# PSUM scratch banks and self-ordering of the Vector-engine modulation dot products beside the layer-0 FFN units

A Trainium2 kernel in raw Bass, reviewed for correctness before it was run.

## The reference

~~~python
import math
import jax
import jax.numpy as jnp
from jax import lax
import numpy as np
D_MODEL = 1024
BATCH = 1
SEQ = 256
DEPTH = 2
GRID_W = 64
CTX_LEN = 256
HEAD_DIM = 64
BRANCH_WIDTH = D_MODEL // 2
N_BRANCH = 4
DIFF_HEADS = BRANCH_WIDTH // (2 * HEAD_DIM)
NA_HEADS = BRANCH_WIDTH // HEAD_DIM
NA_KH = 8
NA_KW = 16
GQA_Q_HEADS = BRANCH_WIDTH // HEAD_DIM
GQA_KV_HEADS = 2
SWA_Q_HEADS = BRANCH_WIDTH // HEAD_DIM
SWA_KV_HEADS = 2
SWA_WINDOW = 128
Q_BLOCK = 128
D_FF = ((8 * D_MODEL // 3 + 255) // 256) * 256
FFN_RES_WEIGHT = 0.5
ROPE_THETA = 10000.0
NORM_EPS = 1e-6
N_MOD = 9
kernel_name = "hybrid_gated_branch_dit_block"
def _segments():
    widths = [
        ("a_q", DIFF_HEADS * 2 * HEAD_DIM), ("a_k", DIFF_HEADS * 2 * HEAD_DIM), ("a_v", DIFF_HEADS * 2 * HEAD_DIM),
        ("b_q", NA_HEADS * HEAD_DIM), ("b_k", NA_HEADS * HEAD_DIM), ("b_v", NA_HEADS * HEAD_DIM),
        ("c_q", GQA_Q_HEADS * HEAD_DIM), ("c_k", GQA_KV_HEADS * HEAD_DIM), ("c_v", GQA_KV_HEADS * HEAD_DIM),
        ("d_q", SWA_Q_HEADS * HEAD_DIM), ("d_k", SWA_KV_HEADS * HEAD_DIM), ("d_v", SWA_KV_HEADS * HEAD_DIM),
    ] + [("gate%d" % i, D_MODEL) for i in range(N_BRANCH)]
    seg, off = {}, 0
    for name, w in widths:
        seg[name] = (off, off + w)
        off += w
    return seg, off
def rms_norm(x, g):
    xf = x.astype(jnp.float32)
    y = xf * lax.rsqrt(jnp.mean(jnp.square(xf), axis=-1, keepdims=True) + NORM_EPS)
    return (y * g.astype(jnp.float32)).astype(x.dtype)
def swiglu(u, wg, wu, wd):
    return (jax.nn.silu(u @ wg) * (u @ wu)) @ wd
def rope_2d_tables(n_tok):
    t = jnp.arange(n_tok, dtype=jnp.int32)
    row = (t // GRID_W).astype(jnp.float32)
    col = (t % GRID_W).astype(jnp.float32)
    n_freq = HEAD_DIM // 4
    inv_freq = ROPE_THETA ** (-jnp.arange(n_freq, dtype=jnp.float32) / n_freq)
    ang = jnp.stack([row[:, None] * inv_freq, col[:, None] * inv_freq], axis=1)
    return jnp.cos(ang), jnp.sin(ang)
def apply_rope_2d(x, cos, sin):
    xf = x.astype(jnp.float32).reshape(x.shape[:-1] + (2, 2, HEAD_DIM // 4))
    x1, x2 = xf[..., 0, :], xf[..., 1, :]
    out = jnp.stack([x1 * cos - x2 * sin, x2 * cos + x1 * sin], axis=-2)
    return out.reshape(x.shape).astype(x.dtype)
def _heads(t, n):
    b, s, _ = t.shape
    return t.reshape(b, s, n, -1).transpose(0, 2, 1, 3)
def _gqa_heads(t, n_kv):
    b, s, _ = t.shape
    return t.reshape(b, s, n_kv, -1, HEAD_DIM).transpose(0, 2, 3, 1, 4)
def _merge(t):
    b, h, s, d = t.shape
    return t.transpose(0, 2, 1, 3).reshape(b, s, h * d)
def _merge_gqa(t):
    b, n, g, s, d = t.shape
    return t.transpose(0, 3, 1, 2, 4).reshape(b, s, n * g * d)
def _diff_split(t):
    b, s, _ = t.shape
    t = t.reshape(b, s, DIFF_HEADS, 2, HEAD_DIM).transpose(3, 0, 2, 1, 4)
    return t[0], t[1]
def _to_blocks(t, axis):
    shp = t.shape
    t = t.reshape(shp[:axis] + (shp[axis] // Q_BLOCK, Q_BLOCK) + shp[axis + 1:])
    return jnp.moveaxis(t, axis, 0)
def _from_blocks(t, axis):
    t = jnp.moveaxis(t, 0, axis)
    shp = t.shape
    return t.reshape(shp[:axis] + (shp[axis] * shp[axis + 1],) + shp[axis + 2:])
def _diff_attend(q1, q2, k1, k2, v, lam):
    scale = HEAD_DIM ** -0.5
    s1 = jnp.einsum('bhqd,bhkd->bhqk', q1, k1).astype(jnp.float32) * scale
    s2 = jnp.einsum('bhqd,bhkd->bhqk', q2, k2).astype(jnp.float32) * scale
    a = jax.nn.softmax(s1, axis=-1) - lam * jax.nn.softmax(s2, axis=-1)
    return jnp.einsum('bhqk,bhkd->bhqd', a.astype(v.dtype), v)
def _mha(q, k, v):
    s = jnp.einsum('bhqd,bhkd->bhqk', q, k).astype(jnp.float32) * HEAD_DIM ** -0.5
    p = jax.nn.softmax(s, axis=-1).astype(v.dtype)
    return jnp.einsum('bhqk,bhkd->bhqd', p, v)
def _gqa_attend(q, k, v, sink_ng=None):
    s = jnp.einsum('bngqd,bnkd->bngqk', q, k).astype(jnp.float32) * HEAD_DIM ** -0.5
    if sink_ng is None:
        p = jax.nn.softmax(s, axis=-1)
    else:
        sk = jnp.broadcast_to(sink_ng[None, :, :, None, None], s.shape[:-1] + (1,))
        p = jax.nn.softmax(jnp.concatenate([s, sk], axis=-1), axis=-1)[..., :-1]
    return jnp.einsum('bngqk,bnkd->bngqd', p.astype(v.dtype), v)
def neighbourhood_attention(q, k, v, k_ctx, v_ctx, rel_bias):
    b, h, s, d = q.shape
    rows = s // GRID_W
    kh, kw = min(NA_KH, rows), min(NA_KW, GRID_W)
    scale = d ** -0.5
    qg = q.reshape(b, h, rows, GRID_W, d)
    kg = k.reshape(b, h, rows, GRID_W, d)
    vg = v.reshape(b, h, rows, GRID_W, d)
    r_idx = jnp.arange(rows, dtype=jnp.int32)
    row_start = jnp.clip(r_idx - kh // 2, 0, rows - kh)
    cq = jnp.arange(GRID_W, dtype=jnp.int32)
    col_idx = jnp.clip(cq - kw // 2, 0, GRID_W - kw)[:, None] + jnp.arange(kw, dtype=jnp.int32)
    col_bias_idx = col_idx - cq[:, None] + (NA_KW - 1)
    def one_row(args):
        q_row, r, r0 = args
        k_slab = lax.dynamic_slice_in_dim(kg, r0, kh, axis=2)
        v_slab = lax.dynamic_slice_in_dim(vg, r0, kh, axis=2)
        k_win = k_slab[:, :, :, col_idx]
        v_win = v_slab[:, :, :, col_idx]
        s_loc = jnp.einsum('bhqd,bhrqkd->bhqrk', q_row, k_win).astype(jnp.float32) * scale
        row_bias_idx = r0 + jnp.arange(kh, dtype=jnp.int32) - r + (NA_KH - 1)
        bias = rel_bias[:, row_bias_idx[None, :, None], col_bias_idx[:, None, :]]
        s_loc = (s_loc + bias.astype(jnp.float32)[None]).reshape(b, h, GRID_W, kh * kw)
        s_ctx = jnp.einsum('bhqd,bhcd->bhqc', q_row, k_ctx).astype(jnp.float32) * scale
        p = jax.nn.softmax(jnp.concatenate([s_loc, s_ctx], axis=-1), axis=-1).astype(v.dtype)
        p_loc = p[..., :kh * kw].reshape(b, h, GRID_W, kh, kw)
        return (jnp.einsum('bhqrk,bhrqkd->bhqd', p_loc, v_win)
                + jnp.einsum('bhqc,bhcd->bhqd', p[..., kh * kw:], v_ctx))
    out = lax.map(one_row, (jnp.moveaxis(qg, 2, 0), r_idx, row_start))
    return jnp.moveaxis(out, 0, 2).reshape(b, h, s, d)
def sliding_window_attention(q, k, v, k_ctx, v_ctx, sink_ng):
    b, n, g, s, d = q.shape
    nb = s // Q_BLOCK
    scale = d ** -0.5
    qb = q.reshape(b, n, g, nb, Q_BLOCK, d)
    def band(t):
        tp = jnp.pad(t.reshape(b, n, nb, Q_BLOCK, d), ((0, 0), (0, 0), (1, 1), (0, 0), (0, 0)))
        return jnp.concatenate([tp[:, :, :-2], tp[:, :, 1:-1], tp[:, :, 2:]], axis=3)
    kb, vb = band(k), band(v)
    qi = jnp.arange(Q_BLOCK, dtype=jnp.int32)
    kj = jnp.arange(3 * Q_BLOCK, dtype=jnp.int32)
    in_window = jnp.abs(kj[None, :] - Q_BLOCK - qi[:, None]) <= SWA_WINDOW
    kpos = (jnp.arange(nb, dtype=jnp.int32)[:, None] - 1) * Q_BLOCK + kj[None, :]
    mask = in_window[None] & ((kpos >= 0) & (kpos < s))[:, None, :]
    s_band = jnp.einsum('bngxqd,bnxkd->bngxqk', qb, kb).astype(jnp.float32) * scale
    s_band = jnp.where(mask, s_band, -jnp.inf)
    s_ctx = jnp.einsum('bngxqd,bncd->bngxqc', qb, k_ctx).astype(jnp.float32) * scale
    s_sink = jnp.broadcast_to(sink_ng[None, :, :, None, None, None], s_ctx.shape[:-1] + (1,))
    p = jax.nn.softmax(jnp.concatenate([s_band, s_ctx, s_sink], axis=-1), axis=-1).astype(v.dtype)
    nk, nc = 3 * Q_BLOCK, k_ctx.shape[2]
    o = (jnp.einsum('bngxqk,bnxkd->bngxqd', p[..., :nk], vb)
         + jnp.einsum('bngxqc,bncd->bngxqd', p[..., nk:nk + nc], v_ctx))
    return o.reshape(b, n, g, s, d)
def token_mixer(u_x, u_c, w_in, w_branch, w_out, diff_lambda, diff_subln, na_bias, qk_gain, sink,
                lam_init, cos, sin, need_ctx):
    seg, _ = _segments()
    def proj(u, name):
        a, bnd = seg[name]
        return u @ w_in[:, a:bnd]
    ys_x, ys_c = [], []
    dl = diff_lambda.astype(jnp.float32)
    lam = jnp.exp(jnp.sum(dl[0] * dl[1])) - jnp.exp(jnp.sum(dl[2] * dl[3])) + lam_init
    q1, q2 = _diff_split(proj(u_x, 'a_q'))
    k1, k2 = _diff_split(proj(u_x, 'a_k'))
    k1c, k2c = _diff_split(proj(u_c, 'a_k'))
    vac = _heads(proj(u_c, 'a_v'), DIFF_HEADS)
    q1, q2 = apply_rope_2d(q1, cos, sin), apply_rope_2d(q2, cos, sin)
    k1_all = jnp.concatenate([apply_rope_2d(k1, cos, sin), k1c], axis=2)
    k2_all = jnp.concatenate([apply_rope_2d(k2, cos, sin), k2c], axis=2)
    va_all = jnp.concatenate([_heads(proj(u_x, 'a_v'), DIFF_HEADS), vac], axis=2)
    o = lax.map(lambda qq: _diff_attend(qq[0], qq[1], k1_all, k2_all, va_all, lam),
                (_to_blocks(q1, 2), _to_blocks(q2, 2)))
    ys_x.append(_merge(rms_norm(_from_blocks(o, 2), diff_subln) * (1.0 - lam_init)))
    if need_ctx:
        q1c, q2c = _diff_split(proj(u_c, 'a_q'))
        oc = _diff_attend(q1c, q2c, k1c, k2c, vac, lam)
        ys_c.append(_merge(rms_norm(oc, diff_subln) * (1.0 - lam_init)))
    kbc = _heads(proj(u_c, 'b_k'), NA_HEADS)
    vbc = _heads(proj(u_c, 'b_v'), NA_HEADS)
    ob = neighbourhood_attention(_heads(proj(u_x, 'b_q'), NA_HEADS), _heads(proj(u_x, 'b_k'), NA_HEADS),
                                 _heads(proj(u_x, 'b_v'), NA_HEADS), kbc, vbc, na_bias)
    ys_x.append(_merge(ob))
    if need_ctx:
        ys_c.append(_merge(_mha(_heads(proj(u_c, 'b_q'), NA_HEADS), kbc, vbc)))
    qc_ = apply_rope_2d(rms_norm(_gqa_heads(proj(u_x, 'c_q'), GQA_KV_HEADS), qk_gain[0]), cos, sin)
    kc_ = apply_rope_2d(rms_norm(_heads(proj(u_x, 'c_k'), GQA_KV_HEADS), qk_gain[1]), cos, sin)
    kcc = rms_norm(_heads(proj(u_c, 'c_k'), GQA_KV_HEADS), qk_gain[1])
    vcc = _heads(proj(u_c, 'c_v'), GQA_KV_HEADS)
    kc_all = jnp.concatenate([kc_, kcc], axis=2)
    vc_all = jnp.concatenate([_heads(proj(u_x, 'c_v'), GQA_KV_HEADS), vcc], axis=2)
    oc_ = lax.map(lambda qb: _gqa_attend(qb, kc_all, vc_all), _to_blocks(qc_, 3))
    ys_x.append(_merge_gqa(_from_blocks(oc_, 3)))
    if need_ctx:
        qcc = rms_norm(_gqa_heads(proj(u_c, 'c_q'), GQA_KV_HEADS), qk_gain[0])
        ys_c.append(_merge_gqa(_gqa_attend(qcc, kcc, vcc)))
    sink_ng = sink.astype(jnp.float32).reshape(SWA_KV_HEADS, SWA_Q_HEADS // SWA_KV_HEADS)
    kdc = _heads(proj(u_c, 'd_k'), SWA_KV_HEADS)
    vdc = _heads(proj(u_c, 'd_v'), SWA_KV_HEADS)
    od = sliding_window_attention(
        apply_rope_2d(_gqa_heads(proj(u_x, 'd_q'), SWA_KV_HEADS), cos, sin),
        apply_rope_2d(_heads(proj(u_x, 'd_k'), SWA_KV_HEADS), cos, sin),
        _heads(proj(u_x, 'd_v'), SWA_KV_HEADS), kdc, vdc, sink_ng)
    ys_x.append(_merge_gqa(od))
    if need_ctx:
        ys_c.append(_merge_gqa(_gqa_attend(_gqa_heads(proj(u_c, 'd_q'), SWA_KV_HEADS), kdc, vdc, sink_ng)))
    def merge_branches(u, ys):
        acc = jax.nn.sigmoid(proj(u, 'gate0')) * (ys[0] @ w_branch[0])
        for i in range(1, N_BRANCH):
            acc = acc + jax.nn.sigmoid(proj(u, 'gate%d' % i)) * (ys[i] @ w_branch[i])
        return acc @ w_out
    y_x = merge_branches(u_x, ys_x)
    y_c = merge_branches(u_c, ys_c) if need_ctx else None
    return y_x, y_c
def _ffn_sublayer(h, mod, k, g_pre, g_post, wg, wu, wd):
    u = rms_norm(h, g_pre) * (1.0 + mod[:, :, 3 * k + 1]) + mod[:, :, 3 * k]
    return h + FFN_RES_WEIGHT * mod[:, :, 3 * k + 2] * rms_norm(swiglu(u, wg, wu, wd), g_post)
def setup_inputs(seed: int = 0) -> dict:
    key = jax.random.key(seed)
    ks = jax.random.split(key, 20)
    _, in_width = _segments()
    f32 = jnp.float32
    def w(k, shape, fan_in, mult=1.0):
        return jax.random.normal(k, shape, f32) * (mult * fan_in ** -0.5)
    def gain(k, shape):
        return 1.0 + 0.05 * jax.random.normal(k, shape, f32)
    return {
        "x": jax.random.normal(ks[0], (BATCH, SEQ, D_MODEL), f32),
        "c": jax.random.normal(ks[1], (BATCH, D_MODEL), f32),
        "ctx": jax.random.normal(ks[2], (BATCH, CTX_LEN, D_MODEL), f32),
        "c_ctx": jax.random.normal(ks[3], (D_MODEL,), f32),
        "w_mod": w(ks[4], (DEPTH, D_MODEL, N_MOD * D_MODEL), D_MODEL, 0.5),
        "b_mod": 0.02 * jax.random.normal(ks[5], (DEPTH, N_MOD * D_MODEL), f32),
        "norm_gain": gain(ks[6], (DEPTH, 6, D_MODEL)),
        "ffn_w_gate": w(ks[7], (DEPTH, 2, D_MODEL, D_FF), D_MODEL),
        "ffn_w_up": w(ks[8], (DEPTH, 2, D_MODEL, D_FF), D_MODEL),
        "ffn_w_down": w(ks[9], (DEPTH, 2, D_FF, D_MODEL), D_FF),
        "w_in": w(ks[10], (DEPTH, D_MODEL, in_width), D_MODEL),
        "w_branch": w(ks[11], (DEPTH, N_BRANCH, BRANCH_WIDTH, D_MODEL), BRANCH_WIDTH),
        "w_out": w(ks[12], (DEPTH, D_MODEL, D_MODEL), D_MODEL),
        "diff_lambda": 0.1 * jax.random.normal(ks[13], (DEPTH, 4, HEAD_DIM), f32),
        "diff_subln": gain(ks[14], (DEPTH, 2 * HEAD_DIM)),
        "na_bias": 0.1 * jax.random.normal(ks[15], (DEPTH, NA_HEADS, 2 * NA_KH - 1, 2 * NA_KW - 1), f32),
        "qk_norm": gain(ks[16], (DEPTH, 2, HEAD_DIM)),
        "sink": 0.5 * jax.random.normal(ks[17], (DEPTH, SWA_Q_HEADS), f32),
    }
def reference(x, c, ctx, c_ctx, w_mod, b_mod, norm_gain, ffn_w_gate, ffn_w_up, ffn_w_down, w_in, w_branch,
              w_out, diff_lambda, diff_subln, na_bias, qk_norm, sink):
    bsz, n_tok, d = x.shape
    cos, sin = rope_2d_tables(n_tok)
    h_x, h_c = x, ctx
    sc, scc = jax.nn.silu(c), jax.nn.silu(c_ctx)
    for l in range(DEPTH):
        last = l == DEPTH - 1
        lam_init = 0.8 - 0.6 * math.exp(-0.3 * l)
        mod_x = (sc @ w_mod[l] + b_mod[l]).reshape(bsz, 1, N_MOD, d)
        mod_c = (scc @ w_mod[l] + b_mod[l]).reshape(1, 1, N_MOD, d)
        g = norm_gain[l]
        h_x = _ffn_sublayer(h_x, mod_x, 0, g[0], g[1], ffn_w_gate[l, 0], ffn_w_up[l, 0], ffn_w_down[l, 0])
        h_c = _ffn_sublayer(h_c, mod_c, 0, g[0], g[1], ffn_w_gate[l, 0], ffn_w_up[l, 0], ffn_w_down[l, 0])
        u_x = rms_norm(h_x, g[2]) * (1.0 + mod_x[:, :, 4]) + mod_x[:, :, 3]
        u_c = rms_norm(h_c, g[2]) * (1.0 + mod_c[:, :, 4]) + mod_c[:, :, 3]
        y_x, y_c = token_mixer(u_x, u_c, w_in[l], w_branch[l], w_out[l], diff_lambda[l], diff_subln[l],
                               na_bias[l], qk_norm[l], sink[l], lam_init, cos, sin, not last)
        h_x = h_x + mod_x[:, :, 5] * rms_norm(y_x, g[3])
        h_x = _ffn_sublayer(h_x, mod_x, 2, g[4], g[5], ffn_w_gate[l, 1], ffn_w_up[l, 1], ffn_w_down[l, 1])
        if not last:
            h_c = h_c + mod_c[:, :, 5] * rms_norm(y_c, g[3])
            h_c = _ffn_sublayer(h_c, mod_c, 2, g[4], g[5], ffn_w_gate[l, 1], ffn_w_up[l, 1], ffn_w_down[l, 1])
    return h_x
_drawn_inputs = setup_inputs
def setup_inputs(seed=0):
    import zlib
    import numpy as np
    out = dict(_drawn_inputs(seed))
    spreads = {}
    factors = {'diff_lambda': 4.549,
     'diff_subln': 2.866,
     'na_bias': 32.311,
     'qk_norm': 8.0,
     'sink': 63.607}
    for name, (base, spread) in spreads.items():
        noise = np.random.default_rng([zlib.crc32(name.encode()), seed]).standard_normal(out[name].shape)
        drawn = base * np.exp(spread * noise) if base else spread * noise
        out[name] = jnp.asarray(drawn.astype(out[name].dtype))
    for name, factor in factors.items():
        out[name] = (out[name] * factor).astype(out[name].dtype)
    return out
~~~

## The kernel before

This version failed with a data race:

~~~text
RaceCondition: Single-core race (core 0)
WRITE(ps) without proper synchronization with prior op WRITE(ps) which is DVE instruction #36, but this WRITE is only synchronized with DVE instructions through #31.
Prior Instruction I-4970 : DVE TENSOR_TENSOR_REDUCE wait:S[mod_landed0]>=16 out=[dt.float32@ps_set+2048:[[4096, 128], [1, 1024]], dt.float32@mod_63_set+32:[[288, 128], [1, 1]]] in=[dt.float32@mod_raw0_72_set:[[1024, 128], [1, 1024]], dt.float32@c_all_82_set:[[2048, 128], [1, 1024]], dt.float32@smalls_62_set+48:[[1710, 128], [1, 1]], 1] isa_opcode=174 verify=True op_name=TENSOR_TENSOR_REDUCE rd1_en=True subdim=0 shape=CustomDveShape.TTSS imm2=0.0 row=1 perf_max=0 stateful=False 
Current Instruction I-4971 : DVE TENSOR_TENSOR_REDUCE out=[dt.float32@ps_set+2048:[[4096, 128], [1, 1024]], dt.float32@mod_63_set+33:[[288, 128], [1, 1]]] in=[dt.float32@mod_raw0_72_set:[[1024, 128], [1, 1024]], dt.float32@c_all_82_set+1024:[[2048, 128], [1, 1024]], dt.float32@smalls_62_set+49:[[1710, 128], [1, 1]], 1] isa_opcode=174 verify=True op_name=TENSOR_TENSOR_REDUCE rd1_en=True subdim=0 shape=CustomDveShape.TTSS imm2=0.0 row=1 perf_max=0 stateful=False 
~~~

Parts that the change does not touch are left out, as marked.

~~~python
import math
from contextlib import ExitStack
import numpy as np
import concourse.bass as bass
from concourse import mybir
F32 = mybir.dt.float32
F32R = mybir.dt.float32r
ALU = mybir.AluOpType
ACT = mybir.ActivationFunctionType
AX = mybir.AxisListType
P = 128
D = 1024
DEPTH = 2
S_X = 256
S_C = 256
S_ALL = S_X + S_C
GRID_W = 64
HD = 64
KT = D // P
BW = D // 2
BT = BW // P
FF = ((8 * D // 3 + 255) // 256) * 256
FT = FF // P
N_MOD = 9
MODT = N_MOD * KT
NA_KH, NA_KW = 8, 16
SWA_WINDOW = 128
EPS = 1e-6
SCALE = HD ** -0.5
MASKED = -1e30
LN_EXP_SET = 6
UNIT = 8 * P
SLOTS = 4
AHEAD = 2
HEAD = 4
DOWN_K = (6, 5, 6, 5)
MOD_GROUPS = DEPTH * N_MOD
MOD_UNITS = MOD_GROUPS * KT
MOD_SLOTS = 2
MOD_PAD = 32
MOD_COLS = D // 4
NA_SLOTS = 4
BRANCHES = "ABCD"
AHEAD_OF = {True: (5, 3, 3, 2), False: (6, 5, 6, 2)}
BEHIND_OF = (2, 1, 1, 1)
N_K = {"A": BT, "B": BT, "C": 1, "D": 1}
SMALL = {}
# ... lines 48 to 53 left out
SMALL_W = SMALL["lam"][0]
UP_ALONE = [(f, g) for f in range(2) for g in range(2)]
DOWN_ALONE = [(r, part) for r in range(2) for part in range(4)]
MOD_FIRST = 2
MOD_ORDER = [1, 0] + list(range(2, MOD_GROUPS))
# ... lines 59 to 68 left out
MODS_AFTER = mods_beside()
# ... lines 70 to 82 left out
STRETCHES = [("up0",), ("down0",), ("Aproj",) + tuple(b + kind for b in BRANCHES for kind in ("window", "mix")) + ("out",),
             ("up2",), ("down2",)]
class Signal:
    def __init__(self, sem, base):
        self.sem, self.base = sem, base
    def at(self, k):
        return self.base + k
class Signals:
    def __init__(self, nc, ctx):
        self.nc, self.ctx, self.sems, self.counts = nc, ctx, {}, {}
    def new(self, name, total):
        if name not in self.sems:
            self.sems[name] = self.ctx.enter_context(self.nc.semaphore(name))
            self.counts[name] = 0
        s = Signal(self.sems[name], self.counts[name])
        self.counts[name] += total
        return s
def past(k):
    return not isinstance(k, int) or k > 0
def repeat(count, body):
    for i in range(count):
        body(i)
def build(nc, tokens, small, cond, weights, mods, na_rows, h_kept, c_kept, out, stop=None):
    STARTS, N_UNITS = unit_starts()
    WIDTHS = [DOWN_K[u % 4] if name.startswith("down") else 8 for layer in range(DEPTH) for name, count in layer_units(layer) for u in range(count)]
    with ExitStack() as ctx:
        start = (nc.sbuf_base + 31) // 32 * 32
        slab = ctx.enter_context(nc.sbuf_tensor("slab", [P, (nc.sbuf_usable_end - start) // 4 - 8], F32))
        del slab
        def place(name, shape, dt, at):
            return nc.alloc_sbuf_tensor_at(name, [P] + shape, dt, offset=start + at)
        KB = 1024
        at = 0
        raw = [place(f"raw{i}", [8, P], F32, at + 4 * KB * i) for i in range(SLOTS)]
        w_low = [place(f"w_low{i}", [8, P], F32R, at + 4 * KB * i) for i in range(SLOTS)]
        at += 16 * KB
        w_high = place("w_high", [SLOTS, 8, P], F32R, at); at += 16 * KB
        u_high = place("u_high", [KT, S_ALL], F32R, at)
        u_low = place("u_low", [KT, S_ALL], F32R, at + 16 * KB)
        y = place("y", [KT, S_ALL], F32, at); at += 32 * KB
        h = place("h", [KT, S_ALL], F32, at); at += 16 * KB
        big = at; at += 96 * KB
        acc_at = at; at += 16 * KB
        smalls = place("smalls", [SMALL_W], F32, at); at += (SMALL_W * 4 + 31) // 32 * 32
        mod = place("mod", [DEPTH * MODT, 2], F32, at); at += DEPTH * MODT * 8
        pre = place("pre", [3 * DEPTH, KT, 2], F32, at); at += 3 * DEPTH * KT * 8
        post = place("post", [3 * DEPTH, KT, 2], F32, at); at += 3 * DEPTH * KT * 8
        c_pad = place("c_pad", [KT, MOD_PAD], F32, at); at += KT * MOD_PAD * 4
        sq = place("sq", [2, S_ALL], F32, at); at += 4 * KB
        rstd = place("rstd", [2, S_ALL], F32, at)
        ssq = place("ssq", [S_ALL], F32, at + 4 * KB)
        cross = place("cross", [S_ALL], F32, at + 6 * KB)
        na_bias = place("na_bias", [NA_SLOTS, 2, S_X], F32, at); at += 8 * KB
        mod_raw = [place("mod_raw0", [D], F32, acc_at + 12 * KB), place("mod_raw1", [D], F32, at)]
        tmp = place("tmp", [2, S_ALL], F32, at); at += 4 * KB
        ones = place("ones", [P], F32, at); at += 512
        stat = place("stat", [2, 6, 2], F32, at); at += 96
        lam = place("lam", [DEPTH, 8], F32, at); at += DEPTH * 32
        eps = place("eps", [2], F32, at); at += 32
        power = place("power", [S_ALL], F32, at); at += 2 * KB
        assert start + at <= nc.sbuf_usable_end, (start + at, nc.sbuf_usable_end)
        hid_high = place("hid_high", [FT, S_ALL], F32R, big)
        hid_low = place("hid_low", [FT, S_ALL], F32R, big + 44 * KB)
        c_all = place("c_all", [2, D], F32, big + 88 * KB)
        c_row = place("c_row", [2, D], F32, acc_at)
        mod_first = [place(f"mod_first{q}", [D], F32, big + 4 * KB * q) for q in range(MOD_FIRST * KT)]
        proj = place("proj", [12, S_ALL], F32, big - 16 * KB)
        at_mix = big + 8 * KB
        q_high = place("q_high", [BT, S_ALL], F32R, at_mix)
        q_low = place("q_low", [BT, S_ALL], F32R, at_mix + 8 * KB)
        k_high = place("k_high", [BT, S_ALL], F32R, at_mix + 16 * KB)
        k_low = place("k_low", [BT, S_ALL], F32R, at_mix + 24 * KB)
        v_high = place("v_high", [4, BW], F32R, at_mix + 32 * KB)
        v_low = place("v_low", [4, BW], F32R, at_mix + 40 * KB)
        a_high = place("a_high", [KT, S_ALL], F32R, at_mix + 16 * KB)
        a_low = place("a_low", [KT, S_ALL], F32R, at_mix + 32 * KB)
        o_a = place("o_a", [BT, S_ALL], F32, at_mix)
        head_rstd = place("head_rstd", [4, S_ALL], F32, at_mix + 48 * KB)
        pt_high = place("pt_high", [2, 4, 2 * P], F32R, at_mix + 48 * KB)
        pt_low = place("pt_low", [2, 4, 2 * P], F32R, at_mix + 56 * KB)
        prob = place("prob", [2, 2, S_ALL], F32, at_mix + 64 * KB)
        gate = place("gate", [KT, S_ALL], F32, at_mix + 72 * KB)
        acc = place("acc", [KT, S_ALL], F32, acc_at)
        silu_g = place("silu_g", [2, S_ALL], F32, acc_at)
        hid = place("hid", [2, S_ALL], F32, acc_at + 4 * KB)
        sq_y = place("sq_y", [2, S_ALL], F32, acc_at)
        hy = place("hy", [2, S_ALL], F32, acc_at + 4 * KB)
        energy = place("energy", [S_ALL], F32, acc_at + 10 * KB)
        lam_in = place("lam_in", [DEPTH, 2, 2, HD], F32, acc_at + 10 * KB)
        mod_row = place("mod_row", [MOD_COLS], F32, acc_at + 8 * KB)
        ps = ctx.enter_context(nc.psum_tensor("ps", [P, 8, 512], F32))
        def sm(name, layer=0, n=1):
            a, w = SMALL[name]
            w //= n
            return smalls[:, a + layer * w:a + (layer + 1) * w]
        def smv(name, layer=0, n=1, pattern=None, **k):
            v = sm(name, layer, n)
            return v.rearrange(pattern, **k) if pattern else v
        ident = sm("ident")
        pairs = sm("pairs")
        gain_of = [smv("gain", l, DEPTH, "p (a k) -> p a k", a=6) for l in range(DEPTH)]
        b_mod = smv("b_mod", pattern="p (t s) -> p t s", s=2)
        signals = Signals(nc, ctx)
        c_loaded = signals.new("c_loaded", 16)
        loaded = signals.new("inputs_loaded", 48)
        mod_first_landed = [signals.new(f"mod_first_landed{q}", 16) for q in range(MOD_FIRST * KT)]
        mod_landed = [signals.new(f"mod_landed{i}", 0) for i in range(MOD_SLOTS)]
        mod_used = signals.new("mod_used", MOD_FIRST * KT)
        mod_done = signals.new("mod_done", MOD_UNITS - MOD_FIRST * KT)
        c_row_loaded = signals.new("c_row_loaded", 16)
        c_spread = signals.new("c_spread", 4)
        c_made = signals.new("c_made", 4)
        c_saved = signals.new("c_saved", 16)
        c_back = signals.new("c_back", 16)
        landed = [signals.new(f"weights_landed{i}", 0) for i in range(SLOTS)]
        high_made = signals.new("weights_high_made", 0)
        low_made = signals.new("weights_low_made", 0)
        used = signals.new("weights_used", 0)
        ones_set = signals.new("ones_set", 3)
        stored = signals.new("stored", 0)
        bias_landed = [signals.new(f"bias_landed{i}", 0) for i in range(NA_SLOTS)]
        h_saved = signals.new("h_saved", 0)
        h_back = signals.new("h_back", 0)
        def fetch(sp, n):
            width = WIDTHS[n]
            if n >= SLOTS:
                sp.wait_ge(used.sem, n - SLOTS + 1)
            sp.dma_start(raw[n % SLOTS][:, 0:width].rearrange("p a b -> p (a b)"), weights[n, :, 0:width * P]).then_inc(landed[n % SLOTS].sem, 16)
        def fetch_mod(sp, q):
            i = q - MOD_FIRST * KT
            if i >= MOD_SLOTS:
                sp.wait_ge(mod_done.sem, i - MOD_SLOTS + 1)
            sp.dma_start(mod_raw[i % MOD_SLOTS][:, :], mods[q]).then_inc(mod_landed[i % MOD_SLOTS].sem, 16)
        def split_high(act, n):
            s, width = n % SLOTS, WIDTHS[n]
            act.wait_ge(landed[s].sem, (n // SLOTS + 1) * 16)
            act.activation(w_high[:, s, 0:width], raw[s][:, 0:width], ACT.Copy).then_inc(high_made.sem, 1)
        def split_low(dve, n):
            s, width = n % SLOTS, WIDTHS[n]
            dve.wait_ge(high_made.sem, n + 1)
            dve.tensor_tensor(w_low[s][:, 0:width], raw[s][:, 0:width],
                              w_high[:, s, 0:width], ALU.subtract).then_inc(low_made.sem, 1)
        def product_high(pe, n, n0, outs, x_high, x_low, first=True, before=None):
            s = n0 % SLOTS
            pe.wait_ge(high_made.sem, n + 1)
            for o, terms in outs:
                for a, (w, x) in enumerate(terms):
                    if before:
                        before(x)
                    pe.matmul(o, w_high[:, s, w], x_high(x), start=first and a == 0, stop=False)
                    pe.matmul(o, w_high[:, s, w], x_low(x), start=False, stop=False)
        def product_low(pe, n, n0, outs, x_high, last=True):
            s = n0 % SLOTS
            pe.wait_ge(low_made.sem, n + 1)
            for o, terms in outs:
                for a, (w, x) in enumerate(terms):
                    done = pe.matmul(o, w_low[s][:, w], x_high(x), start=False, stop=last and a == len(terms) - 1)
            done.then_inc(used.sem, 1)
        def product(pe, n, n0, outs, x_high, x_low, first=True, last=True, before=None):
            product_high(pe, n, n0, outs, x_high, x_low, first, before)
            product_low(pe, n, n0, outs, x_high, last)
        def split_next(act_or_dve, f, n, n0):
            if n + AHEAD < N_UNITS:
                f(act_or_dve, n + AHEAD)
        c_silu = signals.new("c_silu", 1)
        mod_copied = signals.new("mod_row_copied", MOD_FIRST)
        mod_turned = signals.new("mod_turned", MOD_FIRST)
        mod_added = signals.new("mod_added", MOD_FIRST)
        def mod_bank(g):
            return 4 + 2 * (g % 2)
        def mod_first_unit(pe, q):
            g, k = q // KT, q % KT
            pe.wait_ge(mod_first_landed[q].sem, 16)
            for j in range(4):
                done = pe.matmul(ps[MOD_PAD * j:MOD_PAD * (j + 1), mod_bank(g), 0:MOD_COLS], c_pad[:, k],
                                 mod_first[q][:, MOD_COLS * j:MOD_COLS * (j + 1)], start=k == 0, stop=k == KT - 1)
            done.then_inc(mod_used.sem, 1)
        def mod_copy(act, g):
            act.wait_ge(mod_used.sem, KT * (g + 1))
            if g:
                act.wait_ge(mod_turned.sem, g)
            act.activation(mod_row[:, :], ps[:, mod_bank(g), 0:MOD_COLS], ACT.Copy).then_inc(mod_copied.sem, 1)
        def mod_turn(pe, g):
            pe.wait_ge(mod_copied.sem, g + 1)
            if g:
                pe.wait_ge(mod_added.sem, g)
            for c in range(2):
                t = pe.matmul(ps[:, 5, 8 * c:8 * (c + 1)], mod_row[:, c * P:(c + 1) * P], sm("pick"),
                              start=c == 0, stop=c == 1, skip_group_check=True)
            t.then_inc(mod_turned.sem, 1)
        def mod_add(dve, g):
            dve.wait_ge(mod_turned.sem, g + 1)
            tiles = slice(KT * MOD_ORDER[g], KT * (MOD_ORDER[g] + 1))
            dve.tensor_tensor(mod[:, tiles].rearrange("p (j c) s -> p c j s", c=2), ps[:, 5, 0:2 * KT].rearrange("p (c j s) -> p c j s", c=2, s=2),
                              b_mod[:, tiles].rearrange("p (j c) s -> p c j s", c=2), ALU.add).then_inc(mod_added.sem, 1)
        def mod_tile(dve, q):
            i = q - MOD_FIRST * KT
            tile = KT * MOD_ORDER[q // KT] + q % KT
            if i == 0:
                dve.wait_ge(c_made.sem, c_made.at(4))
            dve.wait_ge(mod_landed[i % MOD_SLOTS].sem, 16 * (i // MOD_SLOTS + 1))
            for s in range(2):
                done = dve.tensor_tensor_reduce(out=ps[:, 4:6].rearrange("p a b -> p (a b)"), in0=mod_raw[i % MOD_SLOTS][:, :], in1=c_all[:, s],
                                                scale=1.0, scalar=b_mod[:, tile, s:s + 1], op0=ALU.mult, op1=ALU.add,
                                                accum_out=mod[:, tile, s:s + 1])
            done.then_inc(mod_done.sem, 1)
        def mods_beside_unit(dve, name, u):
            if (name, u) == ("up2", 0):
                dve.wait_ge(c_back.sem, 16)
            for q in MODS_AFTER.get((name, u), ()):
                mod_tile(dve, q)
        def mods_known(dve, group):
            if group < MOD_FIRST:
                dve.wait_ge(mod_added.sem, MOD_FIRST)
            else:
                dve.wait_ge(mod_done.sem, KT * (group + 1 - MOD_FIRST))
        stages = []
        class Stage:
            def tensor(self, pe): pass
            def scalar(self, act): pass
            def vector(self, dve): pass
            def pool(self, pool): pass
        class Modulation(Stage):
            def __init__(self):
                self.lam_steps = signals.new("lam_steps", 5 * DEPTH)
                self.lam_exp = signals.new("lam_exp", DEPTH)
            def tensor(self, pe):
                pe.wait_ge(c_silu.sem, c_silu.at(1))
                for q in range(KT):
                    mod_first_unit(pe, q)
                pe.wait_ge(c_row_loaded.sem, c_row_loaded.at(16))
                for i in range(4):
                    pe.matmul(ps[:, i], ones[0:1, :], c_row[0:1, i // 2, i % 2 * 512:(i % 2 + 1) * 512], start=True, stop=True)\
                        .then_inc(c_spread.sem, 1)
                pe.wait_ge(loaded.sem, loaded.at(48))
                stages[1].sums(pe)
                for q in range(KT, MOD_FIRST * KT):
                    mod_first_unit(pe, q)
                    if q == KT + 1:
                        mod_turn(pe, 0)
                mod_turn(pe, 1)
            def scalar(self, act):
                act.wait_ge(c_loaded.sem, c_loaded.at(16))
                act.wait_ge(ones_set.sem, ones_set.at(3))
                act.activation(c_pad[:, :, 0:2], smv("c", pattern="p (k s) -> p k s", s=2), ACT.Silu).then_inc(c_silu.sem, 1)
                for i in range(4):
                    act.wait_ge(c_spread.sem, c_spread.at(i + 1))
                    act.activation(c_all[:, i // 2, i % 2 * 512:(i % 2 + 1) * 512], ps[:, i], ACT.Silu).then_inc(c_made.sem, 1)
                act.wait_ge(loaded.sem, loaded.at(48))
                for l in range(DEPTH):
                    act.wait_ge(self.lam_steps.sem, self.lam_steps.at(5 * l + 3))
                    act.activation(lam[:, l, 2:4], lam[:, l, 0:2], ACT.Exp).then_inc(self.lam_exp.sem, 1)
                stages[1].statistics(act)
                mod_copy(act, 0)
                mod_copy(act, 1)
                for n in range(AHEAD):
                    split_high(act, n)
            def vector(self, dve):
                dve.wait_ge(loaded.sem, loaded.at(48))
                st = self.lam_steps
                for l in range(DEPTH):
                    lam_init = 0.8 - 0.6 * math.exp(-0.3 * l)
                    dl = lam_in[:, l]
                    prod = tmp[:, l, 0:2 * HD].rearrange("p (a d) -> p a d", a=2)
                    dve.tensor_tensor(prod, dl[:, :, 0], dl[:, :, 1], ALU.mult).then_inc(st.sem, 1)
                    dve.wait_ge(st.sem, st.at(5 * l + 1))
                    dve.tensor_reduce(lam[:, l, 0:2], prod, AX.X, ALU.add).then_inc(st.sem, 1)
                    dve.tensor_scalar(lam[:, l, 6:7], smv("subln", l, DEPTH), 1.0 - lam_init, None, ALU.mult).then_inc(st.sem, 1)
                    dve.wait_ge(self.lam_exp.sem, self.lam_exp.at(l + 1))
                    dve.tensor_tensor(lam[:, l, 4:5], lam[:, l, 3:4], lam[:, l, 2:3], ALU.subtract).then_inc(st.sem, 1)
                    dve.wait_ge(st.sem, st.at(5 * l + 4))
                    dve.tensor_scalar(lam[:, l, 5:6], lam[:, l, 4:5], -lam_init, None, ALU.add).then_inc(st.sem, 1)
                mod_add(dve, 0)
                mod_add(dve, 1)
                for n in range(AHEAD):
                    split_low(dve, n)
        def segments(T):
            return [(0, 0, S_X)] + ([(1, S_X, S_ALL)] if T > S_X else [])
        def load_ln_exp(act):
            act.add_instruction(mybir.InstLoadActFuncSet(name=nc.get_next_instruction_name(), engine=mybir.EngineType.Activation,
                                                         act_func_set_id=LN_EXP_SET))
        def root(act, of, into, steps, scale):
            act.activation(into, of, ACT.Ln, scale=scale, bias=eps[:, 0:1]).then_inc(steps.sem, 1)
            act.wait_ge(steps.sem, steps.at(1))
            act.activation(into, into, ACT.Exp, scale=-0.5).then_inc(steps.sem, 1)
        class Norm(Stage):
            def __init__(self, layer, j, T, result):
                self.l, self.j, self.T, self.result = layer, j, T, result
                self.n0 = STARTS[layer, "Aproj" if j == 1 else f"up{j}"]
                self.shift = layer * MODT + 3 * j * KT
                self.derived = signals.new("pre_derived", 1)
                self.squared = signals.new("h_squared", 0 if result else KT)
                self.summed = signals.new("norm_summed", 3 if result else KT)
                self.y_root = signals.new("y_rstd", 2 if result else 0)
                self.power_steps = signals.new("power_steps", 4 if result else 1)
                self.h_root = signals.new("h_rstd", 2)
                self.y_scaled = signals.new("y_scaled", KT if result else 0)
                self.h_ready = signals.new("h_ready", KT if result else 0)
                self.scaled = signals.new("h_scaled", KT)
                self.whole = signals.new("u_whole", KT)
                self.high = signals.new("u_high_made", KT)
                self.ready = signals.new("u_ready", KT)
            def statistics(self, act):
                T = self.T
                load_ln_exp(act)
                for k in range(KT):
                    if past(k - 1):
                        act.wait_ge(self.summed.sem, self.summed.at(k - 1))
                    act.activation(sq[:, k % 2, 0:T], h[:, k, 0:T], ACT.Square).then_inc(self.squared.sem, 1)
                act.wait_ge(self.summed.sem, self.summed.at(KT))
                root(act, ps[:, 7, 0:T], rstd[:, 1, 0:T], self.h_root, 1.0 / D)
            def sums(self, pe):
                for k in range(KT):
                    pe.wait_ge(self.squared.sem, self.squared.at(k + 1))
                    if k == 0:
                        pe.wait_ge(ones_set.sem, ones_set.at(1))
                    pe.matmul(ps[:, 7, 0:self.T], ones[:, :], sq[:, k % 2, 0:self.T], start=k == 0, stop=k == KT - 1)\
                        .then_inc(self.summed.sem, 1)
            def tensor(self, pe):
                if not self.result:
                    return
                r, T = self.result, self.T
                pe.wait_ge(r.squares.sem, r.squares.at(KT - 1))
                pe.matmul(ps[:, 7, 0:T], ones[:, :], ssq[:, 0:T], start=True, stop=False)
                pe.wait_ge(r.squared.sem, r.squared.at(KT))
                pe.matmul(ps[:, 7, 0:T], ones[:, :], sq[:, 1, 0:T], start=False, stop=True).then_inc(self.summed.sem, 1)
                pe.wait_ge(r.energies.sem, r.energies.at(KT))
                pe.matmul(ps[:, 2, 0:T], ones[:, :], energy[:, 0:T], start=True, stop=True).then_inc(self.summed.sem, 1)
                pe.wait_ge(r.crosses.sem, r.crosses.at(KT - 1))
                pe.matmul(ps[:, 3, 0:T], ones[:, :], cross[:, 0:T], start=True, stop=True).then_inc(self.summed.sem, 1)
            def scalar(self, act):
                T = self.T
                if self.result:
                    act.wait_ge(self.summed.sem, self.summed.at(1))
                    root(act, ps[:, 7, 0:T], rstd[:, 0, 0:T], self.y_root, 1.0 / D)
                for n in range(self.n0 + AHEAD, self.n0 + HEAD):
                    split_high(act, n)
                if self.result:
                    act.wait_ge(self.power_steps.sem, self.power_steps.at(4))
                    root(act, power[:, 0:T], rstd[:, 1, 0:T], self.h_root, 1.0 / D)
                act.wait_ge(self.derived.sem, self.derived.at(1))
                for k in range(KT):
                    act.wait_ge(self.scaled.sem, self.scaled.at(k + 1))
                    if past(k - 1):
                        act.wait_ge(self.ready.sem, self.ready.at(k - 1))
                    for s, a, b in segments(T):
                        i = act.activation(sq[:, k % 2, a:b], tmp[:, k % 2, a:b], ACT.Identity,
                                           bias=mod[:, self.shift + k, s:s + 1], scale=pre[:, 3 * self.l + self.j, k, s:s + 1])
                    i.then_inc(self.whole.sem, 1)
                    act.wait_ge(self.whole.sem, self.whole.at(k + 1))
                    act.activation(u_high[:, k, 0:T], sq[:, k % 2, 0:T], ACT.Copy).then_inc(self.high.sem, 1)
            def vector(self, dve):
                T = self.T
                mods_known(dve, (self.shift + KT) // KT)
                for s in range(2):
                    d = dve.scalar_tensor_tensor(out=pre[:, 3 * self.l + self.j, :, s], in0=mod[:, self.shift + KT:self.shift + 2 * KT, s], scalar=1.0,
                                                 in1=gain_of[self.l][:, 2 * self.j], op0=ALU.add, op1=ALU.mult)
                d.then_inc(self.derived.sem, 1)
                r, R, steps = rstd[:, 0, 0:T], rstd[:, 1, 0:T], self.power_steps
                def scale_y(k):
                    dve.tensor_tensor(y[:, k, 0:T], y[:, k, 0:T], r, ALU.mult).then_inc(self.y_scaled.sem, 1)
                def add_y(k):
                    dve.wait_ge(self.y_scaled.sem, self.y_scaled.at(k + 1))
                    dve.tensor_tensor(h[:, k, 0:T], h[:, k, 0:T], y[:, k, 0:T], ALU.add).then_inc(self.h_ready.sem, 1)
                def low(k):
                    dve.wait_ge(self.high.sem, self.high.at(k + 1))
                    dve.tensor_tensor(u_low[:, k, 0:T], sq[:, k % 2, 0:T], u_high[:, k, 0:T], ALU.subtract).then_inc(self.ready.sem, 1)
                if self.result:
                    dve.wait_ge(self.y_root.sem, self.y_root.at(2))
                    dve.wait_ge(self.summed.sem, self.summed.at(2))
                    dve.tensor_tensor(ssq[:, 0:T], ps[:, 2, 0:T], r, ALU.mult).then_inc(steps.sem, 1)
                    scale_y(0)
                    dve.wait_ge(self.summed.sem, self.summed.at(3))
                    dve.wait_ge(steps.sem, steps.at(1))
                    dve.scalar_tensor_tensor(out=ssq[:, 0:T], in0=ps[:, 3, 0:T], scalar=2.0, in1=ssq[:, 0:T],
                                             op0=ALU.mult, op1=ALU.add).then_inc(steps.sem, 1)
                    dve.wait_ge(steps.sem, steps.at(2))
                    dve.tensor_tensor(ssq[:, 0:T], ssq[:, 0:T], r, ALU.mult).then_inc(steps.sem, 1)
                    dve.wait_ge(steps.sem, steps.at(3))
                    dve.tensor_tensor(power[:, 0:T], power[:, 0:T], ssq[:, 0:T], ALU.add).then_inc(steps.sem, 1)
                    add_y(0)
                    scale_y(1)
                    dve.wait_ge(self.h_ready.sem, self.h_ready.at(1))
                else:
                    dve.wait_ge(self.summed.sem, self.summed.at(KT))
                    dve.tensor_copy(power[:, 0:T], ps[:, 7, 0:T]).then_inc(steps.sem, 1)
                dve.wait_ge(self.h_root.sem, self.h_root.at(2))
                for k in range(KT):
                    if self.result:
                        dve.wait_ge(self.h_ready.sem, self.h_ready.at(k + 1))
                    if past(k - 1):
                        dve.wait_ge(self.whole.sem, self.whole.at(k - 1))
                    dve.tensor_tensor(tmp[:, k % 2, 0:T], h[:, k, 0:T], R, ALU.mult).then_inc(self.scaled.sem, 1)
                    if self.result and 1 <= k < KT - 1:
                        scale_y(k + 1)
                    if k:
                        low(k - 1)
                    if self.result and k < KT - 1:
                        add_y(k + 1)
                low(KT - 1)
                for n in range(self.n0 + AHEAD, self.n0 + HEAD):
                    split_low(dve, n)
            def head(self, pe, banks, W):
# ... lines 486 to 560 left out
        class Result(Stage):
# ... lines 562 to 584 left out
            def take(self, act, m, b):
                T = self.T
# ... lines 587 to 601 left out
            def add(self, dve, m, b):
                T = self.T
# ... lines 604 to 675 left out
        class Residual(Stage):
# ... lines 677 to 691 left out
            def vector(self, dve):
                T = self.T
# ... lines 694 to 703 left out
        class Branch(Stage):
            def __init__(self, layer, index, T, norm, before):
# ... lines 706 to 719 left out
                J = self.J = len(self.steps)
                NP = self.NP = J // 2
# ... lines 722 to 733 left out
                inside = len(parts) - self.behind
                self.points, total, done, upto = [], sum(weights), 0, 0
                for weight in weights:
                    upto += weight
                    end = -(-inside * upto // total)
                    self.points.append(parts[done:end])
                    done = end
                self.points.append(parts[done:])
                if b == "A":
                    gates = [point for point, held in enumerate(self.points) for w, part in held if w < KT]
# ... lines 744 to 857 left out
            def tensor(self, pe):
# ... lines 859 to 868 left out
                for kind, c, _, _ in self.carriers():
# ... lines 870 to 874 left out
                    for i in self.head_items(c):
# ... lines 876 to 880 left out
                        W = self.prep[i][1]
# ... lines 882 to 963 left out
            def heads_rstd(self, act):
                n = len(self.prep)
                load_ln_exp(act)
                for i in range(n):
                    act.wait_ge(self.head_summed.sem, self.head_summed.at(i + 1))
                    W = self.prep[i][1]
# ... lines 970 to 1360 left out
        for layer in range(DEPTH):
            last = layer == DEPTH - 1
            for j in range(3):
                T = S_ALL if j < 2 or not last else S_X
                norm = norms[layer, j] = Norm(layer, j, T, result)
                stages.append(norm)
                if j == 1:
                    T = S_X if last else S_ALL
# ... lines 1369 to 1387 left out
        def _(sp):
# ... lines 1389 to 1400 left out
            for layer in range(DEPTH):
                for name, count in layer_units(layer):
                    for u in range(count):
                        fetch(sp, n)
                        n += 1
                        if (layer, name, u) == (0, "up0", 2 * SLOTS):
                            sp.wait_ge(c_made.sem, c_made.at(4))
                            sp.dma_start(c_kept, c_all[:, :, :]).then_inc(c_saved.sem, 16)
                        if (layer, name, u) == (0, "out", KT - 1):
                            merged = mixers[layer, "D"].merged
                            sp.wait_ge(merged.sem, merged.at(KT))
                            sp.wait_ge(c_saved.sem, 16)
                            sp.dma_start(c_all[:, :, :], c_kept).then_inc(c_back.sem, 16)
                        if name == "Aproj" and u == SLOTS - 1:
                            for k in range(KT):
# ... lines 1416 to 1427 left out
                        if layer == 0 and name[:2] in ("up", "do"):
                            if name[:2] == "up" and u == MOD_SLOTS + 1:
                                norm = norms[layer, int(name[2])]
                                sp.wait_ge(norm.ready.sem, norm.ready.at(KT))
                            for q in MODS_AFTER.get((name, u - MOD_SLOTS), ()):
                                fetch_mod(sp, q)
                            if u == count - 1:
                                for q in [q for v in range(u - MOD_SLOTS + 1, count) for q in MODS_AFTER[name, v]]:
                                    fetch_mod(sp, q)
            for k in range(KT):
# ... lines 1438 to 1469 left out
GQA_ORDER = np.concatenate([np.arange(HD) + HD * hh for t in range(4) for hh in (t, 4 + t)])
# ... lines 1471 to 1554 left out
def kernel(**inputs):
# ... lines 1556 to 1559 left out
    for name, v in lay_out(inputs).items():
        v = np.ascontiguousarray(v, dtype=np.float32)
        arrays[f"in_{name}"] = v
        args.append(nc.dram_tensor(f"in_{name}", v.shape, F32, kind="ExternalInput").ap())
    args.append(nc.dram_tensor("h_kept", (P, KT, S_ALL), F32, kind="Internal").ap())
    args.append(nc.dram_tensor("c_kept", (P, 2, D), F32, kind="Internal").ap())
    args.append(nc.dram_tensor("out_tokens", (P, KT, S_X), F32, kind="ExternalOutput").ap())
# ... lines 1567 to 1571 left out
~~~

## The change

The remaining 128 modulation tiles are computed on the Vector engine as `tensor_tensor_reduce` dot products. The elementwise product goes to PSUM as throwaway output and the sum lands in `mod`. The change gives the two conditioning streams separate scratch areas, banks 4–5 for `s=0` and banks 6–7 for `s=1`, so the two instructions of one tile no longer write the same bytes. From the second tile on, the engine waits for the previous tile's `mod_done`, so that each scratch area is rewritten only after its last write has completed.

~~~diff
--- before.py
+++ after.py
@@ -279,11 +279,13 @@
             i = q - MOD_FIRST * KT
             tile = KT * MOD_ORDER[q // KT] + q % KT
             if i == 0:
                 dve.wait_ge(c_made.sem, c_made.at(4))
+            else:
+                dve.wait_ge(mod_done.sem, i)
             dve.wait_ge(mod_landed[i % MOD_SLOTS].sem, 16 * (i // MOD_SLOTS + 1))
             for s in range(2):
-                done = dve.tensor_tensor_reduce(out=ps[:, 4:6].rearrange("p a b -> p (a b)"), in0=mod_raw[i % MOD_SLOTS][:, :], in1=c_all[:, s],
+                done = dve.tensor_tensor_reduce(out=ps[:, 4 + 2 * s:6 + 2 * s].rearrange("p a b -> p (a b)"), in0=mod_raw[i % MOD_SLOTS][:, :], in1=c_all[:, s],
                                                 scale=1.0, scalar=b_mod[:, tile, s:s + 1], op0=ALU.mult, op1=ALU.add,
                                                 accum_out=mod[:, tile, s:s + 1])
             done.then_inc(mod_done.sem, 1)
         def mods_beside_unit(dve, name, u):
~~~

## The check

The check is the build for the chip, then a run in the instruction-level simulator with its race detector on. The run must end, and the outputs must be finite and agree with the reference within bounds. The ways it can end:

A. it passes
B. a data race: two accesses to the same memory (SBUF, PSUM or DRAM) that nothing orders, a PSUM bank conflict among them
C. a semaphore race: a wait that different increments can meet, or an increment or clear that is not ordered with a wait and can change what the wait sees
D. deadlock or hang: instructions wait on each other for ever, whether the build finds the cycle, the simulator stops, or the run times out
E. NaN or inf turns up in an output or on the way
F. wrong values: finite, but they differ from the reference by more than the check allows
G. a read of memory that was never written or still holds another tile's data, or an access out of bounds
H. the build refuses the kernel: no space, an operand or instruction that the hardware rules do not allow, or a check of the builder such as low-precision accumulation
I. the chip stops the program with an error

## The review, before the run

**The reported fault.** Instruction #36 and the current one were the two `s` writes of tile 0 into the same banks. They now go to `ps[:, 4:6]` and `ps[:, 6:8]`, which are disjoint. Tile i waits `mod_done >= i`, which tile i-1's `s=1` instruction raises. That covers everything earlier on the Vector queue, `s=0` included. This pair is closed.

**Counts.** There are 144 − 16 = 128 increments of `mod_done`, and the largest self-wait is 127. `fetch_mod` still waits `i - MOD_SLOTS + 1`. `mods_known` still asks for `KT * (group + 1 - MOD_FIRST)`. The self-wait always refers to an earlier instruction, so it adds no cycle.

**Landing buffers.** Each `mod_raw` slot has its own semaphore, and tile i+2 is fetched only after tile i is done. `mod_raw1` lies over `tmp`, and SP waits for `norm.ready` before it fills that slot in an up stage. Safe as far as shown.

**Bank 6 at the first tile.** PE writes it through `mod_bank(1)` and ACT reads it in `mod_copy`. `mod_add(1)` waits on `mod_turned`, which follows `mod_copied`. Ordered.

**Bank 7 at the first tile.** Norm (0,0) sums into `ps[:, 7]`. ACT reads it in `root` and Vector copies it to `power`. Counting Vector instructions gives 10 for lambda, 2 `mod_add`, 2 splits, 2 derived, and the copy at #17. The eighth `scaled` is #31, which matches the detector's "through #31". The copy is therefore covered, and `h_root` covers ACT. Safe.

**Bank 7 at the end of down0 and down2.** This place deserves the least trust. Banks 4–5 are untouched by the next norm's opening sums, but bank 7 is not. `Norm.tensor` starts with `pe.wait_ge(r.squares.sem, r.squares.at(KT - 1))` and then `pe.matmul(ps[:, 7, 0:T], ones[:, :], ssq[:, 0:T], start=True, stop=False)`. Nothing there waits on `mod_done`.

What PE knows of Vector at that moment comes from two sources:
- `low_made` for down unit 31. Vector issues that split two units ahead, at step 29.
- `squares` at 7. The last square is added separately from `sq[:, 1]`, so this covers output tiles 0–6 only.

Modulation tiles beside the last units have neither edge. The SP code fetches tiles for the final two units explicitly, through `MODS_AFTER[name, v]` at `u == count - 1`. An even spread of 128 tiles over 152 units (44 + 32 + 44 + 32) would put work beside units 30 and 31.

If `add` follows its own four units, those `s=1` writes come after the sixth tile's sum. PE's bank-7 matmul is then unordered with them. The same holds if Pool adds the squares. The later waits on `energies` and `crosses` come after the bank-7 write, so they cannot help it.

The Trainium skill's PSUM page says engines must be kept apart by bank and quadrant. Here even the bytes overlap, since `s=1` fills all of bank 7.

The order would hold only if the omitted `Result` code runs `add` one tile late on Vector, after the last modulation. The lines shown do not establish that.

**FFN matmul banks.** The up and down banks are not shown. `mod_bank` and `mod_turn` reserve 4, 5 and 6, and the norm uses 7, 2 and 3, so FFN on 0–3 is plausible. A hidden use of 6 or 7 would be the same class of fault.

**c_all.** It shares bytes with `gate`. The save and restore are ordered on SP, and Vector waits `c_back`. Whether the ACT write of `gate` waits for `c_saved` is not visible.

**Shapes and numerics.** Each output is two whole banks, 1024 fp32. `accum_out` columns are distinct, and the sum is seeded with `b_mod`. The `mods` layout is unchanged by this edit. No unwritten read found.

Chances: A 19%, B 69%, C 1%, D 3%, E 1%, F 5%, G 1%, H 1%, I 0%.

Forecast: B.

## The result

The version failed with a data race.

~~~text
PsumBankConflict: PSUM bank conflict (core 0): PE WRITE(ps) and the earlier DVE WRITE(ps) both use PSUM bank 7, partitions 0-31, and nothing orders them: the earlier instruction is DVE instruction #458 and engine PE is only synchronized with DVE instructions through #454. Two engines may not access one 2048-byte PSUM bank within the same 32-partition quadrant at the same time, reads included and whether or not their bytes overlap (here partitions 0-127 on DVE and 0-127 on PE): the bank is one single-ported RAM per partition and the hardware does not arbitrate. On trn2 the NEFF runs to completion and NRT reports TRAINIUM_NC_ERROR_TYPE_PSUM_COLLISION (NRT_EXEC_COMPLETED_WITH_ERR, code 1004), a colliding read can return corrupted data and a colliding Activation or DVE write is mostly dropped; measured for every pairing of a PE write, an Activation read or write and a DVE read or write in one block, clean across quadrants and across banks. Order the two with a semaphore wait, or put them on different banks. (neuron-cc's scheduler fences such pairs, in a pass concourse does not run; Tile serializes the accesses to each PSUM bank.)
Prior Instruction I-5617 : DVE TENSOR_TENSOR_REDUCE out=[dt.float32@ps_set+3072:[[4096, 128], [1, 1024]], dt.float32@mod_63_set+159:[[288, 128], [1, 1]]] in=[dt.float32@mod_raw1_73_set:[[1024, 128], [1, 1024]], dt.float32@c_all_82_set+1024:[[2048, 128], [1, 1024]], dt.float32@smalls_62_set+175:[[1710, 128], [1, 1]], 1] isa_opcode=174 verify=True op_name=TENSOR_TENSOR_REDUCE rd1_en=True subdim=0 shape=CustomDveShape.TTSS imm2=0.0 row=1 perf_max=0 stateful=False 
Current Instruction I-12084 :  PE Matmult wait:S[y_squares_added]>=7 out=[dt.float32@ps_set+3584:[[4096, 128], [1, 512]]] in=[dt.float32@ssq_69_set:[[512, 128], [1, 512]], dt.float32@ones_75_set:[[128, 128], [1, 128]]] start_tensor_calc=True stop_tensor_calc=False tile_size=(128, 128) tile_position=(0, 0) 
~~~

## The repair

A later version passed the same check. Against the failing version:

~~~diff
--- before.py
+++ after.py
@@ -398,18 +398,20 @@
                     pe.wait_ge(self.squared.sem, self.squared.at(k + 1))
                     if k == 0:
                         pe.wait_ge(ones_set.sem, ones_set.at(1))
                     pe.matmul(ps[:, 7, 0:self.T], ones[:, :], sq[:, k % 2, 0:self.T], start=k == 0, stop=k == KT - 1)\
                         .then_inc(self.summed.sem, 1)
             def tensor(self, pe):
                 if not self.result:
                     return
                 r, T = self.result, self.T
+                if (self.l, self.j) in ((0, 1), (1, 0)):
+                    pe.wait_ge(mod_done.sem, (MOD_UNITS - MOD_FIRST * KT) // (2 if self.l == 0 else 1))
                 pe.wait_ge(r.squares.sem, r.squares.at(KT - 1))
                 pe.matmul(ps[:, 7, 0:T], ones[:, :], ssq[:, 0:T], start=True, stop=False)
                 pe.wait_ge(r.squared.sem, r.squared.at(KT))
                 pe.matmul(ps[:, 7, 0:T], ones[:, :], sq[:, 1, 0:T], start=False, stop=True).then_inc(self.summed.sem, 1)
                 pe.wait_ge(r.energies.sem, r.energies.at(KT))
                 pe.matmul(ps[:, 2, 0:T], ones[:, :], energy[:, 0:T], start=True, stop=True).then_inc(self.summed.sem, 1)
                 pe.wait_ge(r.crosses.sem, r.crosses.at(KT - 1))
                 pe.matmul(ps[:, 3, 0:T], ones[:, :], cross[:, 0:T], start=True, stop=True).then_inc(self.summed.sem, 1)
             def scalar(self, act):
~~~

## Why

**What the change did to bank 7.** Before it, both `s` instructions of a modulation tile wrote banks 4–5. The new output is `ps[:, 4 + 2 * s:6 + 2 * s]`, so `s=1` fills banks 6–7. Bank 7 already belongs to the norms: `Norm.tensor` opens with `pe.matmul(ps[:, 7, 0:T], ones[:, :], ssq[:, 0:T], start=True, stop=False)`. The edit made the modulation tiles write that bank too and added no edge between those writes and PE.

**Reading the tool's operands.** A bank holds 512 fp32.
- The prior write, `ps_set+3072` with 1024 elements, covers banks 6 and 7.
- The current write, `ps_set+3584` with 512 elements, is bank 7. The bytes overlap, not only the bank.
- The accumulator is `mod_63_set+159`, and `mod` is `[DEPTH * MODT, 2]`, so 159 is tile 79 with `s=1`. Tile 79 is 9·8 + 7, and `MOD_ORDER[9]` is 9, so q = 79 and i = 79 − 16 = 63. This agrees with the operand `mod_raw1`, since 63 % 2 = 1.
- The matmul waits `S[y_squares_added]>=7` and reads `ssq`. That is `r.squares.at(KT - 1)` with base 0, so it fits the first norm that has a result, (0, 1), after down0.

**The order of events.** Tile i = 63 is the 64th of 128 modulation tiles. Its `s=1` instruction is DVE #458. When PE reaches the bank-7 matmul, its waits cover DVE only through #454. PE waits for seven squares, and that says nothing about a modulation tile queued later on the Vector engine. The later waits on `squared`, `energies` and `crosses` come after the bank-7 write has been issued. So #458 and the matmul may run at the same time or in either order.

**The repair.** For norms (0, 1) and (1, 0) it adds `pe.wait_ge(mod_done.sem, (MOD_UNITS - MOD_FIRST * KT) // (2 if self.l == 0 else 1))`. The total is 144 − 16 = 128, so the values are 64 and 128. `mod_done` is raised by the `s=1` instruction through `done.then_inc(mod_done.sem, 1)`, and tile 63 gives the 64th increment. The wait for 64 therefore passes only once #458 has completed. This is a real ordering edge on the producer's own completion, so it cures the race and does not merely quiet the checker. The version with it passed.

**Why only those two norms.** In the lines shown, the Vector engine's modulation tiles are fetched only beside layer 0's up and down units. Norm (0, 2) follows the mixer, and PE has already passed the wait for 64 by then. Norm (1, 0) follows down2, where the second 64 tiles end. Both added lines bear on the fault, and the repair has no others.

**What is not settled.** The run printed one conflict, so no run shows norm (1, 0) racing without its wait. The same reasoning predicts it (not run). The message does not say which instruction #454 is, or which PE wait brought PE that far. The repair's pass shows that no other use of banks 6–7 is left unordered in the simulator's view.

## On a chip

The harm would be real if the two instructions met in time: the Trainium skill's PSUM page ("PSUM — Partial Sum Buffer") says the hardware does not arbitrate, raises `PSUM_COLLISION` (status 1004) and mostly drops a colliding VectorE write. If the Vector write instead landed between the two bank-7 matmuls, the second would add onto the throwaway product, because by the same page engine writes leave the accumulate bits alone, and the norm's sum of squares would be wrong. No chip run is shown, so how often the two would overlap is open.

## The review in hindsight

The review forecast B and named the place that failed. The deciding step was to list the other users of the newly claimed banks and ask what PE waits on at each. It quoted the opening of `Norm.tensor` and found "Nothing there waits on `mod_done`."

It then checked how far PE's existing waits reach into the Vector queue and saw that tiles beside the last down units fall behind them. The message agrees: the wait is for seven squares, and the writer is four instructions past the last one PE is synchronized with.

It also closed bank 7 at the first tile by counting instructions up to #31, which kept the doubt on the right trip. It left one escape open, that `add` might run a tile late on Vector after the last modulation. The run closed that escape. No real flaw stands out. Its own even spread puts 64 of the 128 tiles beside the first 76 units, so tile 63 could have been named as the likely last one before norm (0, 1), although `mods_beside` is not shown.

## What to carry to other kernels

When a change moves scratch output to other PSUM banks to end one race, list every other user of the new banks at every stage, and name the wait that orders each one against the new writer. A throwaway output still occupies the bank it lands in. A wait on one product of an engine says nothing about work queued after that product on the same engine, so check for a wait that reaches that later work's own completion, as the wait on `mod_done` does here.
